# A change to a kernel

A Trainium2 kernel in raw Bass. Each change is traced through the code before it is run; then its result is given, and at the end why.

## The inputs

From the reference program:

~~~python
D_MODEL = 1024
BATCH = 1
SEQ = 256
DEPTH = 2
CHUNK = 64
N_MIXERS = 2
N_ATTN_LAYERS = (DEPTH + 1) // 2
N_REC_LAYERS = DEPTH // 2
N_HEADS = 16
HEAD_DIM = D_MODEL // N_HEADS
LEFT_CHUNKS = 8
BAND_CHUNKS = LEFT_CHUNKS + 1
BAND = BAND_CHUNKS * CHUNK
MAX_REL_DIST = 128
N_REL = 2 * MAX_REL_DIST + 1
NEG_INF = -1e30
D_RNN = D_MODEL
N_RG_BLOCKS = 8
RG_BLOCK = D_RNN // N_RG_BLOCKS
CONV_WIDTH = 4
RG_C = 8.0
D_FF = 4 * D_MODEL
RMS_EPS = 1e-6
DEPTH_2 = 1
HEAD_DIM_2 = 64
ATTN_WIDTH = D_MODEL // 2
N_ATTN_HEADS = ATTN_WIDTH // HEAD_DIM_2
N_KV_HEADS = 2
KV_WIDTH = N_KV_HEADS * HEAD_DIM_2
WINDOW = 128
BLOCK = 128
ROPE_THETA = 500000.0
ROTARY_DIM = HEAD_DIM_2 // 4
POOL_WINDOWS = (2, 4, 8, 16)
N_POOL_GROUPS = len(POOL_WINDOWS)
POOL_WIDTH = D_MODEL // 2
POOL_GROUP_WIDTH = POOL_WIDTH // N_POOL_GROUPS
MIX_WIDTH = ATTN_WIDTH + POOL_WIDTH
IN_WIDTH = ATTN_WIDTH + 2 * KV_WIDTH + POOL_WIDTH
D_FF_2 = 2816
EPS = 1e-6
_drawn_inputs = setup_inputs
def setup_inputs(seed=0):
    out = dict(first_inputs(seed))
    for name, value in second_inputs(seed + 1).items():
        if name != "x":
            out[name + "_2"] = value
    return out
def setup_inputs(seed=0):
    import zlib
    import numpy as np
    out = dict(_drawn_inputs(seed))
    spreads = {}
    factors = {'rec_b_ga': 28.226,
     'rec_b_gx': 8.0,
     'rec_b_o': 4.418,
     'sink_logits_2': 30.501,
     'ffn2_norm_2': 3.067}
    for name, (base, spread) in spreads.items():
        noise = np.random.default_rng([zlib.crc32(name.encode()), seed]).standard_normal(out[name].shape)
        drawn = base * np.exp(spread * noise) if base else spread * noise
        out[name] = jnp.asarray(drawn.astype(out[name].dtype))
    for name, factor in factors.items():
        out[name] = (out[name] * factor).astype(out[name].dtype)
    return out
~~~

## The kernel

This version passes the check below. Parts that the changes do not touch are left out, as marked.

~~~python
from dataclasses import dataclass, field
import numpy as np
import concourse.bass as bass
from concourse import mybir
F32 = mybir.dt.float32
F32R = mybir.dt.float32r
BF16 = mybir.dt.bfloat16
ACT = mybir.ActivationFunctionType
ALU = mybir.AluOpType
P = 128
S = 256
T = S // P
D = 1024
KB = D // P
EPS = 1e-6
HD = 64
# ... lines 17 to 29 left out
RING = 4
RAW = 4
LOOK = RING - 1
HALVED = 3
WARM = 32
HALF = D // 2
# ... lines 36 to 38 left out
L0, M0, L1, M1, F1, X2, F2 = range(7)
SPREAD = {j: i + 1 for i, j in enumerate((L0, L1, F1, X2, F2))}
SCALED = {L1: 1, F1: 2, X2: 3}
@dataclass
class Ffn:
    j: int
    n0: int
    nu: int
# ... lines 47 to 49 left out
    def each(self):
        return self.nu + 1
    @property
    def bufs(self):
        return 3 if self.nu == 1 else 2
    def sums(self, p, i):
        return (self.g0 if self.nu == 1 else 2 * self.g0 - G_NU2) + self.nu * p + i + 1
    def banks(self, p, i):
        b = 4 + 2 * (p % 2 if self.nu == 1 else i)
        return b, b + 1
    def ups(self, p):
        return self.n0 if p == 0 else self.n0 + self.each * p - 1
    def down(self, p):
        return self.n0 + self.each * (p + 2) - 2 if p < self.pairs - 1 else self.n0 + self.each * self.pairs - 1
N_V, N_QK, N_WO = 0, 4, 12
# ... lines 65 to 67 left out
FF1 = Ffn(F1, 92, 2, 11, 32)
# ... lines 69 to 72 left out
def bcast(ap, *dims):
    return bass.AP(tensor=ap.tensor, offset=ap.offset, ap=[list(ap.ap[0])] + [list(d) for d in dims])
# ... lines 75 to 78 left out
def build(nc, A, out):
    def sb(name, shape, dt=F32):
        return nc.alloc_sbuf_tensor(name, shape, dt)[tuple(slice(None) for _ in shape)]
# ... lines 82 to 85 left out
    xT = sb("xT", [P, KB, 2, S], F32R)
    xT_hi, xT_lo = xT[:, :, 0, :], xT[:, :, 1, :]
# ... lines 88 to 110 left out
    bank = [nc.alloc_psum_tensor(f"bank{i}", [P, 512], F32)[:, :] for i in range(8)]
    acc = [[bank[0], bank[1]], [bank[2], bank[3]]]
# ... lines 113 to 129 left out
    hi_done, lo_done, used = sem("hi_done"), sem("lo_done"), sem("used")
# ... lines 131 to 143 left out
    turned, xhi_done, xlo_done = sem("turned"), sem("xhi_done"), sem("xlo_done")
# ... lines 145 to 171 left out
    def ffn_pieces(ups, down, pairs):
        order = [u_src(w, 0) for w in ups]
        for p in range(1, pairs):
            order += [u_src(w, p * 2 * P) for w in ups]
# ... lines 176 to 207 left out
    turn_banks = [[bank[i] for i in {L0: (5, 6, 7, 4), X2: (6, 7, 4, 5)}.get(j, (6, 7, 0, 2))] for j in range(7)]
    MIX_BANK = {0: 0, 1: 2, 4: 0}
    spread_bank = {L0: bank[7], L1: bank[7], F1: bank[1], X2: bank[7], F2: bank[1]}
# ... lines 211 to 225 left out
    def rec_home(p):
        if p < 3:
            return pair(z_hi[:, p, :]), pair(z_lo[:, p, :])
        return blocks(xT_hi, p), blocks(xT_lo, p)
# ... lines 230 to 235 left out
    pc_bank, d_bank, y_bank = [bank[1], bank[3]], [bank[1], bank[3]], [bank[2], bank[1]]
# ... lines 237 to 241 left out
    class Heads:
# ... lines 243 to 252 left out
        def values(self, j, hd):
            n = hd if self.sinks else 2 * j + hd
            return slice(n * HD, (n + 1) * HD)
# ... lines 256 to 259 left out
        def turn_bank(self, j, hd):
            return bank[0 if not self.sinks and hd and j < 5 else 7]
        def pp(self, j, hd):
            return self.homes[-1 if j == self.pairs - 1 else 0][hd]
        def cut(self, t):
            return slice(self.off[t], self.off[t] + self.widths[t])
# ... lines 266 to 272 left out
    def o_home(slot):
        if slot == 0:
            return pair(z_hi[:, 2, :]), pair(z_lo[:, 2, :])
        here = slice(2 * slot, 2 * slot + 2)
        return xT_hi[:, here, :], xT_lo[:, here, :]
    def rms_pair():
        return bcast(rms, [0, 2], [1, S])
    def two(ap):
        return bcast(ap, [0, 2], [1, S])
    def row_bcast(a, n, rows=P):
        return bass.AP(tensor=a.tensor, offset=a.offset, ap=[[0, rows], [1, n]])
    def sync(e):
        def x_part(i):
            here = slice([0, 2 * P, HALF][i], [2 * P, HALF, D][i])
            e.dma_start(h[:, :, here], A["x"].rearrange("(t p) c -> p t c", p=P)[:, :, here]).then_inc(x_in[i], 16)
        x_part(0)
        for n, src in enumerate(pieces):
            if n >= RAW:
                e.wait_ge(lo_done, n - RAW + 1)
            if n in BY_HEAD:
                for i, part in enumerate(src):
# ... lines 294 to 299 left out
            dst = raw[n % RAW].rearrange("p (k c) -> p k c", k=src.shape[1])
            if n == 0:
                e.dma_start(dst[:, 0, 0:HALF], src[:, 0, 0:HALF]).then_inc(landed_left, 16)
                e.dma_start(dst[:, 0, HALF:D], src[:, 0, HALF:D]).then_inc(landed_first[0], 16)
                e.dma_start(dst[:, 1, :], src[:, 1, :]).then_inc(landed[0], 16)
                x_part(1)
            elif n < HALVED:
                e.dma_start(dst[:, 0, :], src[:, 0, :]).then_inc(landed_first[n], 16)
                e.dma_start(dst[:, 1, :], src[:, 1, :]).then_inc(landed[n], 16)
                if n == 1:
                    x_part(2)
            else:
                e.dma_start(dst, src).then_inc(landed[n % RAW], 16)
        right = slice(HALF, D)
# ... lines 314 to 319 left out
    def scalar(e):
        def hi(n):
            e.wait_ge(landed[n % RAW], 16 * (n // RAW + 1 + sum(m <= n and (n - m) % RAW == 0 for m in BY_HEAD)))
            if n >= RING:
                e.wait_ge(used, n - RING + 1)
            e.activation(*by_channel(n, w_hi[n % RING], raw[n % RAW]), ACT.Copy).then_inc(hi_done, 1)
        def hi_part(n, kk):
            here = slice(kk * D, (kk + 1) * D)
            e.wait_ge(landed[n] if kk else landed_first[n], 16)
            e.activation(w_hi[n][:, here], raw[n][:, here], ACT.Copy).then_inc(hi_done if kk else hi_first, 1)
        def hi_half(half):
            here = slice(half * HALF, (half + 1) * HALF)
            e.wait_ge(landed_first[0] if half else landed_left, 16)
            e.activation(w_hi[0][:, here], raw[0][:, here], ACT.Copy).then_inc(hi_first if half else hi_left, 1)
        def x_hi(j, k):
            e.wait_ge(turned, KB * j + k + 1)
            e.activation(xT_hi[:, k, :], turn_banks[j][k % 4][:, 0:S], ACT.Copy,
# ... lines 337 to 346 left out
        def turn(j, later):
            for t in range(T):
                square(j, 0, t)
            for k in range(4):
                x_hi(j, k)
            hi(later)
            for t in range(T):
                square(j, 1, t)
            for k in range(4, KB):
                x_hi(j, k)
        def low_leaves(f, p, i):
            e.wait_ge(used, f.ups(p) + i + 1)
            if f.sums(p, i) > 1:
                e.wait_ge(z_sum, 2 * f.sums(p, i) - 2)
            for b, n in enumerate(f.banks(p, i)):
                e.activation(low[:, b * S:(b + 1) * S], bank[n][:, S:2 * S], ACT.Copy).then_inc(z_low, 1)
# ... lines 363 to 367 left out
        def z_finish(f, p):
            g, s = f.g0 + p, p % f.bufs
            if f.nu == 1 or p:
                low_leaves(f, p, f.nu - 1)
            e.wait_ge(z_f, g + 1)
            if p >= f.bufs:
                e.wait_ge(used, f.down(p - f.bufs) + 1)
            e.activation(z_hi[:, s, :], tmp[f.nu], ACT.Copy).then_inc(zhi_done, 1)
# ... lines 376 to 379 left out
        def feed_forward(f, beside=None):
            if f.nu == 2:
                low_leaves(f, 0, 0)
            if f.j != M1:
                hi(f.n0 + LOOK)
            if f.nu == 2:
                if f.j == F1:
                    normed_squares()
                low_leaves(f, 0, 1)
                hi(f.n0 + 1 + LOOK)
                gate(f, 0)
            z_finish(f, 0)
            if f.j == M1:
                hi(f.n0 + LOOK)
            for p in range(1, f.pairs):
                n = f.ups(p)
# ... lines 396 to 399 left out
                if f.nu == 2:
# ... lines 401 to 404 left out
                if n + f.nu + LOOK < TOTAL:
                    hi(n + f.nu + LOOK)
# ... lines 407 to 413 left out
        def exps(a, j, heads=(0, 1)):
            for hd in heads:
                e.wait_ge(a.sd, 4 * j + 2 * hd + 2)
                c = slice(2 * hd, 2 * hd + 2)
                e.activation(es[:, c], sd[:, c], ACT.Exp).then_inc(a.es, 1)
                e.wait_ge(a.nm, 2 * j + hd + 1)
                for t in range(T):
                    c = 2 * hd + t
                    p_ = a.pp(j, hd)[:, a.cut(t)]
                    ex = e.activation(p_, p_, ACT.Exp, bias=nm[:, c:c + 1], accum_out=sm[:, c:c + 1])
                ex.then_inc(a.ex, 1)
        def scale_weights(a, j, hd):
            e.wait_ge(a.rc, 2 * j + hd + 1)
            for t in range(T):
                c = 2 * hd + t
                p_ = a.pp(j, hd)[:, a.cut(t)]
# ... lines 430 to 437 left out
        def normed_weights(a, j):
            for hd in range(2):
                e.wait_ge(a.nm, 2 * j + hd + 1)
                for t in range(T):
                    c = 2 * hd + t
                    p_ = a.pp(j, hd)[:, a.cut(t)]
# ... lines 444 to 446 left out
        def split_o(a, m):
            e.wait_ge(a.oo, 2 * m + 2)
            if m == 1:
                e.wait_ge(used, N_QK + 8)
            e.activation(o_home(m)[0], blocks(a.q, m), ACT.Copy).then_inc(mix_hi, 1)
        for g, n in enumerate(VEC_ROWS):
# ... lines 453 to 475 left out
        for t in range(T):
            e.wait_ge(v_closed, t + 1)
            e.wait_ge(rstd_done, SPREAD[L0])
            for half in range(2):
                if t and half:
                    e.wait_ge(used, N_V + 4)
# ... lines 482 to 516 left out
        turn(M0, N_WO + 3 + LOOK)
        feed_forward(FM0, bias_hi)
        turn(L1, N_REC - 1 + LOOK)
        def gates(n):
            dst = bank[n % 4]
            e.wait_ge(gates_done, n + 1)
            e.activation(rr[:, n, :], dst[:, 0:S], ACT.Sigmoid, bias=col("b_ga", n)).then_inc(r_done, 1)
            if n >= 4:
                e.wait_ge(bx_done, n // 2 - 1)
            e.activation(ig[n // 2 % 2][:, n % 2, :], dst[:, S:2 * S], ACT.Sigmoid,
# ... lines 527 to 544 left out
        def mixed(p):
            e.wait_ge(o_done, p + 1)
            if p == 3:
                e.wait_ge(used, N_REC + 8)
# ... lines 549 to 581 left out
        hi(FM1.n0)
        turn(M1, FM1.n0 + 1)
        hi(FM1.n0 + 2)
        feed_forward(FM1)
        turn(F1, FF1.n0 - 1 + LOOK)
        feed_forward(FF1)
        turn(X2, N_MIX - 1 + LOOK)
        def pc_leave(t):
            if t == 0:
                e.wait_ge(pc_closed, 1)
            else:
                e.wait_ge(used, N_MIX + 4)
# ... lines 594 to 597 left out
        def pool_split(p, homes):
            e.wait_ge(pool_y, 2 * p + 2)
            if p:
                e.wait_ge(used, N_MIX + 5)
# ... lines 602 to 604 left out
        def o_leaves(j):
# ... lines 606 to 609 left out
            e.activation(xT_hi[:, 4 + j, :], bank[6][:, 0:S] if j else q2[:, 0, :], ACT.Copy).then_inc(mix_hi, 1)
# ... lines 611 to 613 left out
        for t in range(T):
            e.activation(v2[:, t, :], bank[7][:, t * P:(t + 1) * P], ACT.Copy).then_inc(v2_done, 1)
# ... lines 616 to 638 left out
        pool_split(1, [xT_hi[:, 2 + i, :] for i in range(2)])
# ... lines 640 to 645 left out
        hi(FF2.n0)
# ... lines 647 to 655 left out
        hi(FF2.n0 + 1)
        o_leaves(3)
        turn(F2, N_OUT + 3 + LOOK)
# ... lines 659 to 676 left out
    def vector(e):
        def lo(n):
            e.wait_ge(hi_done, n + 1)
            low_, here, high = by_channel(n, w_lo[n % RING], raw[n % RAW], r32(w_hi[n % RING]))
            e.tensor_tensor(low_, here, high, ALU.subtract).then_inc(lo_done, 1)
        def lo_part(n, kk):
            here = slice(kk * D, (kk + 1) * D)
            e.wait_ge(hi_done if kk else hi_first, n + 1)
            e.tensor_tensor(w_lo[n][:, here], raw[n][:, here], r32(w_hi[n][:, here]),
                            ALU.subtract).then_inc(lo_done if kk else lo_first, 1)
        def lo_half(half):
            here = slice(half * HALF, (half + 1) * HALF)
# ... lines 689 to 691 left out
        def add(j, n_next, half, t):
            here = slice(half * HALF, (half + 1) * HALF)
            if (half, t) == (1, 1):
                e.wait_ge(used, n_next)
# ... lines 696 to 700 left out
        def x_lo(j, k):
# ... lines 702 to 705 left out
            e.scalar_tensor_tensor(out=xT_lo[:, k, :], in0=turn_banks[j][k % 4][:, 0:S], scalar=gains[j][:, k:k + 1],
                                   in1=r32(xT_hi[:, k, :]), op0=ALU.mult, op1=ALU.subtract).then_inc(xlo_done, 1)
# ... lines 708 to 712 left out
        def diags(j):
            if j == F1:
# ... lines 715 to 719 left out
        def turn(j, n_next, ahead=LOOK - 1):
            if j in SCALED:
                e.wait_ge(scale_done, SCALED[j])
            for t in range(T):
                add(j, n_next, 0, t)
            for k in range(4):
                x_lo(j, k)
            for t in range(T):
                add(j, n_next, 1, t)
            for k in range(4, KB):
                x_lo(j, k)
            variance(j)
            if j == X2:
                lo(N_MIX + 1)
            lo(n_next + ahead)
            if j in SPREAD and j != F1:
                diags(j)
        def spread(j):
            e.wait_ge(spread_done, SPREAD[j])
            e.tensor_copy(rms, spread_bank[j][:, 0:S]).then_inc(rms_done, 1)
        def sums(f, p, i, t):
            e.wait_ge(used, f.ups(p) + i + 1)
            for b, n in enumerate(f.banks(p, i)):
                e.wait_ge(z_low, 2 * f.sums(p, i) - 1 + b)
                here = slice(b * S, (b + 1) * S)
                e.tensor_tensor(t[:, here], bank[n][:, 0:S], low[:, here], ALU.add).then_inc(z_sum, 1)
# ... lines 746 to 752 left out
        def z_finish(f, p):
            g_, s = f.g0 + p, p % f.bufs
            if f.nu == 1:
# ... lines 756 to 771 left out
        def normed_h():
            e.wait_ge(in_norm_final, 16)
            e.wait_ge(turned, KB * F1 + KB)
            e.wait_ge(rstd_done, SPREAD[F1])
# ... lines 776 to 785 left out
        def feed_forward(f, beside=None):
            if f.nu == 2:
                sums(f, 0, 0, tmp[0])
                if f.j == F1:
                    normed_h()
            if f.j != M1:
                lo(f.n0 + LOOK)
            if f.nu == 2:
                if f.j == F1:
                    normed_variance()
                sums(f, 0, 1, tmp[1])
                lo(f.n0 + 1 + LOOK)
                if f.j == F1:
                    both_rstds()
                    diags(F1)
            if f.nu == 1:
                e.wait_ge(var_done, f.j + 1)
                e.reciprocal(down_scale, var).then_inc(scale_done, 1)
            else:
                spread(f.j)
# ... lines 806 to 808 left out
            if f.j == M1:
                lo(f.n0 + LOOK)
            for p in range(1, f.pairs):
                n = f.ups(p)
# ... lines 813 to 816 left out
                if f.nu == 2:
# ... lines 818 to 821 left out
                if n + f.nu + LOOK < TOTAL and not (f.j == F1 and p == f.pairs - 1):
                    lo(n + f.nu + LOOK)
# ... lines 824 to 830 left out
        def mask_and_max(a, j, hd):
# ... lines 832 to 834 left out
            for t in range(T):
                c = 2 * hd + t
                e.tensor_tensor_reduce(a.pp(j, hd)[:, a.cut(t)], bank[4 + hd][:, a.cut(t)], a.masks(j, hd, t), 1.0, NEG,
                                       ALU.add, ALU.max, mx[:, c:c + 1]).then_inc(a.tm, 1)
            c = slice(2 * hd, 2 * hd + 2)
# ... lines 840 to 850 left out
        def factor(a, j, hd):
            c = slice(2 * hd, 2 * hd + 2)
# ... lines 853 to 860 left out
        def copy_turned(a, j):
# ... lines 862 to 865 left out
            e.tensor_copy(a.pt[0][:, 0:n], bank[7][:, 0:n]).then_inc(a.pt0, 1)
        def keep_o(a, j):
            e.wait_ge(a.pv, j + 1)
            e.wait_ge(a.qklo, a.is_split(j))
            e.tensor_copy(a.q[:, j, :], bank[6][:, 0:S]).then_inc(a.oo, 1)
# ... lines 871 to 906 left out
        def qk_leave(m):
            to = (kT if m % 2 else qT)[:, m // 2 * 2:m // 2 * 2 + 2, :]
            e.wait_ge(used, N_QK + m + 1)
            e.scalar_tensor_tensor(out=to, in0=pair(bank[1 + m % 3]), scalar=1.0 if m % 2 else QSCALE,
# ... lines 911 to 917 left out
        e.tensor_copy(cols, bank[0][:, 0:ncols]).then_inc(cols_done, 1)
        e.wait_ge(cols_done, 1)
        e.wait_ge(turned, 1)
        e.tensor_scalar(xT_hi[:, 0, :], turn_banks[L0][0][:, 0:S], gains[L0][:, 0:1], None, ALU.mult).then_inc(x_first, 1)
# ... lines 922 to 934 left out
        e.tensor_copy(er[0:N_HEADS, FAR:ER], bcast(table[0:N_HEADS, FAR:FAR + 1], [0, ER - FAR])).then_inc(er_far, 1)
# ... lines 936 to 946 left out
        spread(L0)
# ... lines 948 to 1005 left out
        turn(M0, FM0.n0)
        feed_forward(FM0, bias_split)
        turn(L1, N_REC)
        def x_pair(p):
            e.wait_ge(used, N_REC + p + 1)
            e.tensor_tensor(xb[:, 2 * p:2 * p + 2, CONV - 1:], pair(bank[4 + p % 3]), rms_pair(),
# ... lines 1012 to 1021 left out
        def y_pair(p):
            e.wait_ge(used, N_REC + 4 + p + 1)
            e.tensor_tensor(xb[:, 2 * p:2 * p + 2, 0:S], pair(bank[[5, 6, 7, 4][p]]), rms_pair(),
# ... lines 1025 to 1045 left out
        e.tensor_scalar(xb[:, :, 0:CONV - 1], bcast(vec("b_in")[:, 0:1], [1, KB], [0, CONV - 1]), -1.0, None,
                        ALU.mult).then_inc(conv_pad, 1)
        lo(N_REC + 3)
        spread(L1)
# ... lines 1050 to 1094 left out
        lo(FM1.n0)
        turn(M1, FM1.n0, 1)
        lo(FM1.n0 + 2)
        feed_forward(FM1)
        turn(F1, FF1.n0)
        feed_forward(FF1)
        turn(X2, N_MIX)
        def mix_leave(m, dst, scale=1.0):
            e.wait_ge(used, N_MIX + m + 1)
            e.scalar_tensor_tensor(out=dst, in0=pair(bank[MIX_BANK[m]]), scalar=scale, in1=rms_pair(), op0=ALU.mult,
                                   op1=ALU.mult).then_inc(mix_left, 1)
        def rope(n, dst, src, x, c, s_):
# ... lines 1107 to 1110 left out
            e.tensor_tensor(dst, src, c, ALU.mult).then_inc(cos_done, 1)
# ... lines 1112 to 1115 left out
            e.tensor_tensor(dst, dst, x, ALU.add).then_inc(rope_done, 1)
# ... lines 1117 to 1127 left out
        def o_rest(j):
            e.wait_ge(mix_hi, 13 + j)
            e.tensor_tensor(xT_lo[:, 4 + j, :], bank[6][:, 0:S] if j else q2[:, 0, :], r32(xT_hi[:, 4 + j, :]),
                            ALU.subtract).then_inc(mix_lo, 1)
        lo(N_MIX + 3)
        spread(X2)
# ... lines 1134 to 1162 left out
        pool_split(1, *([xx[:, 2 + i, :] for i in range(2)] for xx in (xT_lo, xT_hi)))
# ... lines 1164 to 1178 left out
        lo(FF2.n0)
        o_rest(3)
        lo(FF2.n0 + 1)
        turn(F2, FF2.n0)
        feed_forward(FF2)
        e.wait_ge(in_norm_last, 16)
        e.wait_ge(scale_done, 4)
        for t in range(T):
            for half in range(2):
                if (t, half) == (1, 1):
                    e.wait_ge(used, TOTAL)
                else:
                    e.wait_ge(last_closed, 2 * t + half + 1)
                here = slice(half * HALF, (half + 1) * HALF)
                e.scalar_tensor_tensor(out=h[:, t, here], in0=acc[t][half], scalar=down_scale[:, t:t + 1],
                                       in1=h[:, t, here], op0=ALU.mult, op1=ALU.add).then_inc(last_h, 1)
                if half:
                    e.wait_ge(last_ss, 2 * t + 1)
                    e.tensor_scalar(var[:, t:t + 1], ssq[:, 2 * t:2 * t + 1], 1.0 / D, EPS, ALU.mult,
                                    ALU.add).then_inc(last_var, 1)
                e.wait_ge(last_h, 2 * t + half + 1)
                hn_ = e.tensor_tensor(hn[:, t, here], h[:, t, here], nf[:, here], ALU.mult)
            hn_.then_inc(last_hn, 1)
            e.wait_ge(last_root, t + 1)
            e.reciprocal(rstd[:, t:t + 1], root[:, t:t + 1]).then_inc(last_r, 1)
            e.wait_ge(last_r, t + 1)
            e.wait_ge(last_hn, t + 1)
            e.tensor_scalar(res[:, t, HALF:], hn[:, t, HALF:], rstd[:, t:t + 1], None, ALU.mult).then_inc(last_right, 1)
    def gpsimd(e):
        def rstds(j):
            e.wait_ge(var_done, j + 1)
            e.tensor_tensor(rstd, var, minus_half, ALU.pow).then_inc(rstd_done, 1)
        e.memset(zeros, 0.0).then_inc(consts, 1)
        e.memset(ident, 0.0).then_inc(consts, 1)
        e.wait_ge(consts, 2)
        e.affine_select(out=ident, in_=ident, compare_op=ALU.not_equal, fill=1.0, base=0, pattern=[[-1, P]],
                        channel_multiplier=1).then_inc(consts, 1)
        e.memset(ones, 1.0).then_inc(consts, 1)
        e.memset(minus_half, -0.5).then_inc(consts, 1)
        e.dma_start(table[0:N_HEADS, :], A["rel"]).then_inc(in_rel, 16)
        e.wait_ge(er_near, 1)
        e.wait_ge(er_far, 1)
        e.dma_start(er_dram, er[0:N_HEADS, :]).then_inc(er_out, 16)
        e.wait_ge(consts, 5)
        rstds(L0)
        e.wait_ge(er_out, 16)
        e.dma_start(bias, bass.AP(tensor=er_dram.tensor, offset=0, ap=[[1, P], [ER, N_HEADS], [1, S]])).then_inc(
            in_bias, 16)
        e.wait_ge(in_bias, 16)
        e.memset(bias[0:CHUNK, :, 0:CHUNK], NEG).then_inc(bias_done, 1)
        e.wait_ge(var_done, M0 + 1)
        e.dma_start(gate_w[:, 0], A["w_ga"].rearrange("n c e -> c n e")).then_inc(in_gate_a, 16)
        e.dma_start(gate_w[:, 1], A["w_gx"].rearrange("n c e -> c n e")).then_inc(in_gate_x, 16)
        e.dma_start(pool_w, A["pool_w"].rearrange("n c e -> c n e")).then_inc(in_pool_w, 16)
        e.dma_start(sink, row_bcast(A["sink"], HEADS_2)).then_inc(in_sink, 16)
        e.dma_start(bo_raw, row_bcast(A["b_o"], D)).then_inc(in_b_o, 16)
        rstds(L1)
        def bx(p):
            e.wait_ge(ig_done, 2 * p + 2)
            e.tensor_tensor(blocks(xc, p), blocks(xc, p), ig[p % 2], ALU.mult).then_inc(bx_done, 1)
        def squares(p):
            e.wait_ge(a_done, 2 * p + 2)
            if p >= 2:
                e.wait_ge(m_done, p - 1)
            e.tensor_tensor(sq[p % 2], blocks(rr, p), blocks(rr, p), ALU.mult).then_inc(sq_done, 1)
        for p in range(4):
            bx(p)
        for p in range(4):
            squares(p)
        e.wait_ge(var_done, M1 + 1)
        e.dma_start(nf, row_bcast(A["norm_final"], D)).then_inc(in_norm_final, 16)
        rstds(F1)
        e.wait_ge(hn_var, 1)
        e.tensor_tensor(rstd2, var, minus_half, ALU.pow).then_inc(hn_rstd, 1)
        e.dma_start(cs_t, A["rope"]).then_inc(in_rope, 16)
        e.dma_start(mask2, A["mask2"]).then_inc(in_mask2, 16)
        e.dma_start(pool_m, A["pool_m"]).then_inc(in_pool_m, 16)
        rstds(X2)
        rstds(F2)
        e.dma_start(nf, row_bcast(A["norm_last"], D)).then_inc(in_norm_last, 16)
    def tensor(e):
        def split(n):
            e.wait_ge(hi_done, n + 1)
            e.wait_ge(lo_done, n + 1)
        def u_block(n, k, dst):
            whi = w_hi[n % RING].rearrange("p (k c) -> p k c", k=KB)
# ... lines 1265 to 1273 stand in the diff
        def u_wide(n, k, banks):
            whi = w_hi[n % RING].rearrange("p (k c) -> p k c", k=KB)
            wlo = w_lo[n % RING].rearrange("p (k c) -> p k c", k=KB)
            for b, i in enumerate(banks):
                cut = slice(b * P, (b + 1) * P)
                e.matmul(bank[i], whi[:, k, cut], xT[:, k, :, :].rearrange("p b s -> p (b s)"), start=(k == 0),
                         stop=False, skip_group_check=True)
                last = e.matmul(bank[i][:, 0:S], wlo[:, k, cut], xT_hi[:, k, :], start=False, stop=(k == KB - 1),
                                skip_group_check=True)
            return last
        def u_piece(n, dst, between=None, block=u_block):
            split(n)
            for k in range(KB):
                mm = block(n, k, dst)
                if k == KB - 1:
                    mm.then_inc(used, 1)
                if between and k in between:
                    between[k]()
        def d_part(n, lhs, t, kks, halves, first=False, last=False):
            whi = w_hi[n % RING].rearrange("p (k c) -> p k c", k=2)
            wlo = w_lo[n % RING].rearrange("p (k c) -> p k c", k=2)
            for kk in kks:
                xhi, xlo = lhs(kk, t)
                for x, ws in ((xhi, (whi, wlo)), (xlo, (whi,))):
                    for w in ws:
                        for half in halves:
                            mm = e.matmul(acc[t][half], x, w[:, kk, half * 512:(half + 1) * 512],
                                          start=(first and kk == 0 and x is xhi and w is whi),
                                          stop=(last and kk == 1 and x is xlo), skip_group_check=True)
            return mm
        def d_piece(n, lhs, first=False):
            split(n)
            d_part(n, lhs, 0, (0, 1), (0, 1), first)
            d_part(n, lhs, 1, (0, 1), (0, 1), first).then_inc(used, 1)
        def from_xT(i):
            return lambda kk, t: (xT_hi[:, 2 * i + kk, t * P:(t + 1) * P], xT_lo[:, 2 * i + kk, t * P:(t + 1) * P])
        def from_z(s):
            return lambda kk, t: (z_hi[:, s, kk * S + t * P:kk * S + (t + 1) * P],
                                  z_lo[:, s, kk * S + t * P:kk * S + (t + 1) * P])
        def turn(j, k):
            for t in range(T):
                if j:
                    e.wait_ge(h_added, 4 * (j - 1) + 2 * (k // 4) + t + 1)
                else:
                    e.wait_ge(x_in[min(k // 2, 2)], 16)
                if t == 0 and k >= 4:
                    e.wait_ge(xlo_done, KB * j + k - 3)
                tr = e.transpose(turn_banks[j][k % 4][:, t * P:(t + 1) * P], h[:, t, k * P:(k + 1) * P], ident)
            tr.then_inc(turned, 1)
        def closing(two, j, rest=None):
            n2, lhs2 = two
            split(n2)
            for t in range(T):
                d_part(n2, lhs2, t, (0, 1), (0,), last=True).then_inc(acc_done, 1)
            if rest:
                rest()
                for k in range(4):
                    turn(j, k)
            d_part(n2, lhs2, 0, (0, 1), (1,), last=True).then_inc(acc_done, 1)
            if not rest:
                for k in range(4):
                    turn(j, k)
            d_part(n2, lhs2, 1, (0, 1), (1,), last=True).then_inc(used, 1)
        def closing_tokens(one, two, closed, halves=(0, 1)):
            (n1, lhs1), (n2, lhs2) = one, two
            d_part(n1, lhs1, 1, (0, 1), halves).then_inc(used, 1)
            d_part(n2, lhs2, 1, (0, 1), (0,), last=True).then_inc(closed, 1)
            d_part(n2, lhs2, 1, (0, 1), (1,), last=True).then_inc(used, 1)
        def first_u_piece(j, n, dst, block=u_block):
            split(n)
            for k in range(KB):
                e.wait_ge(xlo_done, KB * j + k + 1)
                mm = block(n, k, dst)
                if k == 1:
                    for i in range(4, KB):
                        turn(j, i)
            mm.then_inc(used, 1)
        def spread(j):
            for t in range(T):
                e.wait_ge(diag_done, 2 * SPREAD[j] - 1 + t)
                sp_ = e.matmul(spread_bank[j][:, t * P:(t + 1) * P], ones[:, 0:P], diag[:, t, :], start=True, stop=True)
            sp_.then_inc(spread_done, 1)
        def feed_forward(f, j_next):
            def ups(p, between=None):
                for i in range(f.nu):
                    before = p - 2 if f.nu == 1 else p - 1
                    if before >= 0:
                        e.wait_ge(z_sum, 2 * f.sums(before, i))
                    u_piece(f.ups(p) + i, f.banks(p, i), between if i == 0 else None, u_wide)
            def z_ready(p):
                e.wait_ge(zhi_done, f.g0 + p + 1)
                e.wait_ge(zlo_done, f.g0 + p + 1)
            first_u_piece(f.j, f.n0, f.banks(0, 0), u_wide)
            for i in range(1, f.nu):
                u_piece(f.n0 + i, f.banks(0, i), None, u_wide)
            for p in range(1, f.pairs - 1):
                ups(p, {7 if f.j == F1 else 4: lambda: spread(f.j)} if p == 1 and f.nu == 2 else None)
                z_ready(p - 1)
                d_piece(f.down(p - 1), from_z((p - 1) % f.bufs), first=(p == 1))
            p = f.pairs - 1
            ups(p)
            one, two = ((f.down(x), from_z(x % f.bufs)) for x in (p - 1, p))
            z_ready(p - 1)
            split(one[0])
            if j_next is None:
                d_part(*one, 0, (0, 1), (0, 1))
                d_part(*one, 1, (0, 1), (0,))
                z_ready(p)
                split(two[0])
                for half in range(2):
                    d_part(*two, 0, (0, 1), (half,), last=True).then_inc(last_closed, 1)
                closing_tokens(one, two, last_closed, (1,))
            else:
                for t, half in ((0, 0), (1, 0), (0, 1)):
                    d_part(*one, t, (0, 1), (half,))
                z_ready(p)
                closing(two, j_next, lambda: d_part(*one, 1, (0, 1), (1,)).then_inc(used, 1))
        def scores(a, j):
            (q_hi, k_hi), (q_lo, k_lo) = qk_home(a, j)
            e.wait_ge(a.qklo, a.is_split(j))
            if j:
                e.wait_ge(a.tm, 4 * j)
            for t in range(T):
                w, tok = a.widths[t], slice(t * P, (t + 1) * P)
                for i, (q, k) in enumerate(((q_hi, k_hi), (q_hi, k_lo), (q_lo, k_hi))):
                    for hd in range(2):
                        r = slice(hd * HD, (hd + 1) * HD)
                        mm = e.matmul(bank[4 + hd][:, a.cut(t)], q[r, tok], k[r, 0:w], start=(i == 0), stop=(i == 2))
                        if (t, i) == (T - 1, 2):
                            mm.then_inc(a.s, 1)
        def turn_weights(a, j, hd):
            e.wait_ge(a.pn, 2 * j + hd + 1)
            dst = a.turn_bank(j, hd)
            if hd and dst is bank[7]:
                e.wait_ge(a.pt0, j + 1)
            elif j:
                e.wait_ge(a.pt0, j)
                e.wait_ge(a.pt1, j)
            for i, (t, kt) in enumerate(a.tiles):
                o = a.off[t] + kt * P
                tr = e.transpose(dst[:, i * P:(i + 1) * P], a.pp(j, hd)[:, o:o + P], ident)
            tr.then_inc(a.tr, 1)
        def apply_normed(a, j):
            e.wait_ge(a.pt0, j + 1)
            e.wait_ge(a.pt1, j + 1)
            if a.sinks and j >= 2:
                e.wait_ge(mix_lo, 12 + j)
            elif j:
                e.wait_ge(a.oo, j)
            for kt in range(T):
                mine = [i for i, (_, kk) in enumerate(a.tiles) if kk == kt]
                here, to = slice(mine[0] * P, (mine[-1] + 1) * P), slice(a.tiles[mine[0]][0] * P, S)
                for hd in range(2):
                    mm = e.matmul(bank[6][hd * HD:(hd + 1) * HD, to], a.v[:, kt, a.values(j, hd)], a.pt[hd][:, here],
                                  start=(kt == 0), stop=(kt == T - 1), skip_group_check=True)
            mm.then_inc(a.pv, 1)
        e.wait_ge(consts, 1)
        for i in range(WARM):
            e.matmul(bank[3][:, 0:P], zeros, zeros, start=True, stop=True)
        e.wait_ge(consts, 3)
        for g in range(2):
            rows = VEC_ROWS[g]
            e.wait_ge(vec_in[g], 16)
            e.transpose(bank[0][:, g * P:g * P + rows], vec_rows[0:rows, g, :], ident[0:rows, 0:rows]).then_inc(
                vec_turned, 1)
        for k in range(2):
            turn(L0, k)
        def v_products(n, kk, halves, x_low, w_low, first):
            x, w = (xT_lo if x_low else xT_hi)[:, 2 * n + kk, :], (w_lo if w_low else w_hi)[n]
            for t in range(T):
                for half in halves:
                    o = kk * D + half * HALF
                    mm = e.matmul(acc[t][half], x[:, t * P:(t + 1) * P], w[:, o:o + HALF], start=first, stop=False,
                                  skip_group_check=True)
            return mm
        def v_part(n, kk, halves, high, low):
            if (n, kk) == (0, 0):
                e.wait_ge(x_first, 1)
            else:
                e.wait_ge(xhi_done, KB * L0 + 2 * n + kk)
            e.wait_ge(*high)
            v_products(n, kk, halves, False, False, (n, kk) == (0, 0))
            e.wait_ge(xlo_done, KB * L0 + 2 * n + kk + 1)
# ... lines 1457 to 1462 left out
        for k in range(2, 4):
            turn(L0, k)
        v_part(0, 1, (0, 1), (hi_done, 1), (lo_done, 1)).then_inc(used, 1)
        for k in range(4, KB):
            turn(L0, k)
        v_part(1, 0, (0, 1), (hi_first, 2), (lo_first, 2))
        v_part(1, 1, (0, 1), (hi_done, 2), (lo_done, 2)).then_inc(used, 1)
        one, two = (N_V + 2, from_xT(2)), (N_V + 3, from_xT(3))
        e.wait_ge(xlo_done, KB * L0 + KB)
        split(N_V + 2)
        d_part(*one, 0, (0, 1), (0, 1))
        split(N_V + 3)
        d_part(*two, 0, (0, 1), (0, 1), last=True).then_inc(v_closed, 1)
        closing_tokens(one, two, v_closed)
        spread(L0)
        def qk_piece(m, steps=()):
            n, dst = N_QK + m, bank[1 + m % 3]
# ... lines 1480 to 1482 left out
            split(n)
            for k in range(KB):
                mm = u_block(n, k, dst)
                if k == KB - 1:
                    mm.then_inc(used, 1)
# ... lines 1488 to 1502 left out
        split(N_WO)
# ... lines 1504 to 1508 left out
        d_part(N_WO, from_z(2), 1, (0, 1), (0, 1), True).then_inc(used, 1)
        apply_normed(a1, 5)
        turn_weights(a1, 6, 0)
        split(N_WO + 1)
# ... lines 1513 to 1516 left out
        d_part(N_WO + 1, from_xT(1), 1, (0, 1), (0, 1)).then_inc(used, 1)
# ... lines 1518 to 1520 left out
        one, two = (N_WO + 2, from_xT(2)), (N_WO + 3, from_xT(3))
        split(N_WO + 2)
# ... lines 1523 to 1527 left out
        d_part(*one, 1, (0, 1), (1,)).then_inc(used, 1)
# ... lines 1529 to 1531 left out
        def gates(n):
            dst = bank[n % 4]
# ... lines 1534 to 1536 left out
            e.matmul(dst[:, 0:S], gate_w[:, 0, n, :], xc[:, n, :], start=True, stop=True)
            e.matmul(dst[:, S:2 * S], gate_w[:, 1, n, :], xc[:, n, :], start=True, stop=True).then_inc(gates_done, 1)
        first_u_piece(L1, N_REC, bank[4])
        u_piece(N_REC + 1, bank[5], {3: lambda: spread(L1)})
        e.wait_ge(in_gate_a, 16)
        e.wait_ge(in_gate_x, 16)
        for m, dst, beside in ((2, bank[6], {1: 0, 6: 2}), (3, bank[4], {6: 4}), (4, bank[5], {6: 6}), (5, bank[6], {})):
            if m >= 3:
                e.wait_ge(x_left, m - 2)
            u_piece(N_REC + m, dst, {k: lambda n=n: (gates(n), gates(n + 1)) for k, n in beside.items()})
        e.wait_ge(rms_done, SPREAD[L1])
        u_piece(N_REC + 6, bank[7])
        e.wait_ge(x_left, 4)
        u_piece(N_REC + 7, bank[4])
# ... lines 1551 to 1553 left out
        for t in range(T):
            for half in range(2):
                r = slice(32 * (2 * t + half), 32 * (2 * t + half) + 2)
                e.matmul(acc[t][half], both[r, :], b_o[r, half * HALF:(half + 1) * HALF], start=True, stop=False,
                         skip_group_check=True)
# ... lines 1559 to 1561 left out
        one, two = (N_RO + 2, from_z(2)), (N_RO + 3, from_xT(3))
        e.wait_ge(mix_lo, 4 + 3)
        split(N_RO + 2)
# ... lines 1565 to 1567 left out
        closing(two, M1, lambda: d_part(*one, 1, (0, 1), (1,)).then_inc(used, 1))
        feed_forward(FM1, F1)
        feed_forward(FF1, X2)
        def pc_part(i, t, kks):
            n = N_MIX + 2 + i
            whi = w_hi[n % RING].rearrange("p (k c) -> p k c", k=4)
            wlo = w_lo[n % RING].rearrange("p (k c) -> p k c", k=4)
            tok = slice(t * P, (t + 1) * P)
            for kk in kks:
                k = 4 * i + kk
                e.matmul(pc_bank[t], xT_hi[:, k, tok], whi[:, kk, :], start=(k == 0), stop=False, skip_group_check=True)
                e.matmul(pc_bank[t], xT_hi[:, k, tok], wlo[:, kk, :], start=False, stop=False, skip_group_check=True)
                mm = e.matmul(pc_bank[t], xT_lo[:, k, tok], whi[:, kk, :], start=False, stop=(k == KB - 1),
                              skip_group_check=True)
            return mm
        def turn_v():
            e.wait_ge(mix_left, 1)
            e.wait_ge(rms_done, SPREAD[X2])
            for t in range(T):
                e.transpose(bank[7][:, t * P:(t + 1) * P], kv[:, S + t * P:S + (t + 1) * P], ident).then_inc(
                    v_turned, 1)
        def pool_means(p):
            e.wait_ge(in_pool_m, 16)
            e.wait_ge(pc_left, 2)
            for i in range(2):
                g = 2 * p + i
                e.matmul(d_bank[p][:, i * S:i * S + BAND1], pcT[:, 0, g * P:(g + 1) * P], pool_m[:, 0, g, 0:BAND1],
                         start=True, stop=False, skip_group_check=True)
                mm = e.matmul(d_bank[p][:, i * S + BAND0:(i + 1) * S], pcT[:, 1, g * P:(g + 1) * P],
                              pool_m[:, 1, g, BAND0:], start=False, stop=True, skip_group_check=True)
            mm.then_inc(pool_d, 1)
# ... lines 1599 to 1604 left out
        first_u_piece(X2, N_MIX, bank[MIX_BANK[0]])
        u_piece(N_MIX + 1, bank[MIX_BANK[1]], {2: lambda: spread(X2), 6: turn_v})
        split(N_MIX + 2)
        pc_part(0, 0, (0, 1))
        pc_part(0, 0, (2, 3))
        pc_part(0, 1, range(4)).then_inc(used, 1)
        scores(a2, 0)
        split(N_MIX + 3)
        pc_part(1, 0, range(4)).then_inc(pc_closed, 1)
        pc_part(1, 1, range(4)).then_inc(used, 1)
# ... lines 1615 to 1619 left out
        u_piece(N_MIX + 4, bank[MIX_BANK[4]], {
# ... lines 1621 to 1625 left out
        split(N_OUT)
# ... lines 1627 to 1632 left out
        d_part(N_OUT, from_z(2), 0, (0, 1), (1,), True).then_inc(used, 1)
        scores(a2, 2)
        split(N_OUT + 1)
# ... lines 1636 to 1639 left out
        d_part(N_OUT + 1, from_xT(1), 1, (0, 1), (1,)).then_inc(used, 1)
        turn_weights(a2, 2, 1)
        e.wait_ge(mix_lo, 14)
        one, two = (N_OUT + 2, from_xT(2)), (N_OUT + 3, from_xT(3))
        split(N_OUT + 2)
# ... lines 1645 to 1651 left out
        d_part(*one, 1, (0, 1), (1,)).then_inc(used, 1)
# ... lines 1653 to 1655 left out
    with nc.Block() as block:
        @block.sync
        def _(e):
            sync(e)
        @block.scalar
        def _(e):
            scalar(e)
        @block.vector
        def _(e):
            vector(e)
        @block.gpsimd
        def _(e):
            gpsimd(e)
        @block.tensor
        def _(e):
            tensor(e)
def shape_constants():
# ... lines 1673 to 1688 left out
    for g, w in enumerate(POOL_WINDOWS):
# ... lines 1690 to 1727 left out
~~~

## The check

Each version is built for the chip and then run in the instruction-level simulator with its race detector on. The run must end, and the outputs must be finite and agree with the reference within bounds. A version can fail by a data race, a semaphore race, a deadlock, NaN or inf, wrong values, a read of memory that it has not written, or a refusal by the build. The simulator fills memory that was never written with NaN and refuses most reads of bytes that still belong to an earlier tile.

## Change 1, to the kernel above

~~~diff
--- before.py
+++ after.py
@@ -1265,9 +1265,8 @@
             wlo = w_lo[n % RING].rearrange("p (k c) -> p k c", k=KB)
             for b in range(2):
                 o, cut = dst[:, b * S:(b + 1) * S], slice(b * P, (b + 1) * P)
-                e.matmul(o, whi[:, k, cut], xT_hi[:, k, :], start=(k == 0 and b == 0), stop=False,
+                e.matmul(bcast(o, [0, 2], [1, S]), whi[:, k, cut], xT[:, k, :, :], start=(k == 0 and b == 0), stop=False,
                          skip_group_check=True)
-                e.matmul(o, whi[:, k, cut], xT_lo[:, k, :], start=False, stop=False, skip_group_check=True)
                 last = e.matmul(o, wlo[:, k, cut], xT_hi[:, k, :], start=False, stop=(k == KB - 1),
                                 skip_group_check=True)
             return last
~~~

### Trace

1. The single hunk is in `u_block(n, k, dst)`. It removes `e.matmul(o, whi..., xT_lo[:, k, :], start=False...)`. The high-weight matmul's moving operand grows from `xT_hi[:, k, :]` to `xT[:, k, :, :]`, and its output becomes `bcast(o, [0, 2], [1, S])`. The `wlo` matmul is unchanged. The buffers touched are `xT`, `w_hi`, and the PSUM banks passed as `dst`. No semaphore, tag or allocation changes.

2. Shapes. `xT` is `[P, KB, 2, S]`, so `xT[:, k, :, :]` is [128, 2, 256]: 512 moving columns, first the 256 of `xT_hi`, then the 256 of `xT_lo`. The output pattern is [[row, 128], [0, 2], [1, 256]]. That also makes 512 columns, but they cover only 256 distinct words, 1 KiB. With b = 0 these are columns 0..255 of the bank, with b = 1 columns 256..511. The Trainium skill's TensorE page allows 512 moving columns, and the output stays in one bank. The partitions come from dim 0. Element counts agree, and `xT` is F32R like the two views that were used before.

3. Are the low halves of `xT` ready when the merged matmul issues? In `first_u_piece`, `e.wait_ge(xlo_done, KB * j + k + 1)` comes before `block(n, k, dst)`. `x_lo` on VectorE reads `xT_hi[:, k, :]` to produce its result, so the high half is ready earlier still. For k = 0 of L1 the count is 8 * j + 1; for k = 7 it is 8 * j + 8. For `qk_piece`, the tensor queue has already passed `e.wait_ge(xlo_done, KB * L0 + KB)`. The old order read high and low between the same waits, so no wait has left with the deleted line.

4. Reuse of `xT` and of the weight slots: `mm.then_inc(used, 1)` hangs on `last`, the `wlo` matmul, which is still the last issued. MATMULs finish in program order by the TensorE page, so `used` still covers the merged one. The stop flag also stays on `last` at k = 7.

5. What does the merged matmul leave for k = 0, b = 0? Its flag is `start=(k == 0 and b == 0)`, which is True. The PSUM page of the Trainium skill describes this flag as clearing the bank's bits and then overwriting with the output data directly. Column c of `o` is named twice, by moving column c (`whi`·`xT_hi`) and by moving column 256 + c (`whi`·`xT_lo`). Both elements belong to the same overwriting instruction. The second replaces the first: word c ends as `whi`·`xT_lo` for k = 0, and `whi`·`xT_hi` is gone. Formerly the first matmul overwrote and a separate one with `start=False` added.

6. Can a later instruction restore the product? The next one is `wlo[:, k, cut]` times `xT_hi` with `start=False`; it adds only the small correction. Then k = 1..7 add their own blocks. The main product of channel block k = 0, one of eight, is missing for output rows of b = 0.

7. The b = 1 half at k = 0 has `start=False`. The b = 0 start cleared the bits of the whole bank, columns 256..511 included. If elements are handled one after another, the first pass overwrites and sets the bit, and the second adds. For k = 1 and k = 7, bits are set and both passes would add. If instead the old contents are read once for the whole instruction, one of the two products is lost everywhere. The Trainium skill does not say how a repeated destination inside one matmul is treated. Either reading leaves step 5 in place.

8. Which results depend on it? `first_u_piece(L1, N_REC, bank[4])`, the `u_piece(N_REC + m, ...)` calls, `qk_piece`, `first_u_piece(X2, N_MIX, ...)` and the `u_piece` calls for `N_MIX + 1` and `N_MIX + 4` use `u_block`. `x_pair` and `mix_leave` read `pair(bank[...])` directly and scale it. Half of the channels of Q, K, the recurrent inputs and the mixer inputs therefore lack one eighth of the contraction, replaced by a rounding remainder. This is far beyond rounding. All words are written, so the values stay finite.

9. `u_wide` is unaffected: it writes high and low products to columns 0..255 and 256..511 and joins them in `sums`. Bank sharing between engines is as before, since the same columns are touched within the same waits.

10. Ranking: the lost k = 0 product is on every schedule and shows as finite wrong values. A build refusal of a zero-step output is possible, but no printed line or stated rule supports it. A pass would need the starting matmul to add its second pass to its first. The forecast is wrong values.

Verdict before the run: it gives wrong values (chance of passing: 13 in 100).

### Result

The version was refused by the build.

~~~text
AssertionError: Matmult output 0 (bank1): the access pattern [[512, 128], [0, 2], [1, 256]] ([step, count] pairs, steps in elements) names some elements more than once. No semaphore wait can go between two writes of one instruction, and bass does not define which of them stays (an accumulating DMA loses additions). Name each element once, or split the instruction into several, each waiting for the one before to complete.
  line 1670, in _: tensor(e)
  line 1491, in tensor: qk_piece(0)
  line 1484, in qk_piece: mm = u_block(n, k, dst)
  line 1268, in u_block: e.matmul(bcast(o, [0, 2], [1, S]), whi[:, k, cut], xT[:, k, :, :], start=(k == 0 and b == 0), stop=False,
~~~

## Why change 1 failed

Another version passed the same check. Against the failing version (the hunks that bear on the fault; 2 others are left out):

~~~diff
--- before.py
+++ after.py
@@ -1265,25 +1265,48 @@
             wlo = w_lo[n % RING].rearrange("p (k c) -> p k c", k=KB)
             for b in range(2):
                 o, cut = dst[:, b * S:(b + 1) * S], slice(b * P, (b + 1) * P)
-                e.matmul(bcast(o, [0, 2], [1, S]), whi[:, k, cut], xT[:, k, :, :], start=(k == 0 and b == 0), stop=False,
+                e.matmul(o, whi[:, k, cut], xT_hi[:, k, :], start=(k == 0 and b == 0), stop=False,
                          skip_group_check=True)
+                e.matmul(o, whi[:, k, cut], xT_lo[:, k, :], start=False, stop=False, skip_group_check=True)
                 last = e.matmul(o, wlo[:, k, cut], xT_hi[:, k, :], start=False, stop=(k == KB - 1),
                                 skip_group_check=True)
             return last
-        def u_wide(n, k, banks):
+        def wide_high(n, k, banks):
             whi = w_hi[n % RING].rearrange("p (k c) -> p k c", k=KB)
+            for b, i in enumerate(banks):
+                e.matmul(bank[i], whi[:, k, b * P:(b + 1) * P], xT[:, k, :, :].rearrange("p b s -> p (b s)"),
+                         start=(k == 0), stop=False, skip_group_check=True)
+        def wide_low(n, k, banks):
             wlo = w_lo[n % RING].rearrange("p (k c) -> p k c", k=KB)
             for b, i in enumerate(banks):
-                cut = slice(b * P, (b + 1) * P)
-                e.matmul(bank[i], whi[:, k, cut], xT[:, k, :, :].rearrange("p b s -> p (b s)"), start=(k == 0),
-                         stop=False, skip_group_check=True)
-                last = e.matmul(bank[i][:, 0:S], wlo[:, k, cut], xT_hi[:, k, :], start=False, stop=(k == KB - 1),
-                                skip_group_check=True)
+                last = e.matmul(bank[i][:, 0:S], wlo[:, k, b * P:(b + 1) * P], xT_hi[:, k, :], start=False,
+                                stop=(k == KB - 1), skip_group_check=True)
             return last
-        def u_piece(n, dst, between=None, block=u_block):
+        def wide_piece(n, banks, inside=None):
+            e.wait_ge(hi_done, n + 1)
+            for k in range(KB):
+                wide_high(n, k, banks)
+            e.wait_ge(lo_done, n + 1)
+            for k in range(KB):
+                mm = wide_low(n, k, banks)
+                if k == KB - 1:
+                    mm.then_inc(used, 1)
+                if inside and k in inside:
+                    inside[k]()
+        def first_wide_piece(j, n, banks):
             split(n)
             for k in range(KB):
-                mm = block(n, k, dst)
+                e.wait_ge(xlo_done, KB * j + k + 1)
+                wide_high(n, k, banks)
+                mm = wide_low(n, k, banks)
+                if k == 1:
+                    for i in range(4, KB):
+                        turn(j, i)
+            mm.then_inc(used, 1)
+        def u_piece(n, dst, between=None):
+            split(n)
+            for k in range(KB):
+                mm = u_block(n, k, dst)
                 if k == KB - 1:
                     mm.then_inc(used, 1)
                 if between and k in between:
~~~

The build stops at `e.matmul(bcast(o, [0, 2], [1, S]), whi[:, k, cut], xT[:, k, :, :], ...)`. `bcast` keeps the partition pair of `o` and appends `[0, 2], [1, 256]`, so with the bank row of 512 elements the output pattern is `[[512, 128], [0, 2], [1, 256]]`. It covers 512 elements per partition but only 256 distinct words, each named twice: once for the column from `xT_hi` and once for the column from `xT_lo`.

The rule comes from the message: one instruction may not name an output element more than once, because no semaphore wait fits between two writes of one instruction and bass does not define which write stays. The refusal therefore depends on the pattern alone, not on values, flags or schedule. It falls on the first traced use, `qk_piece(0)`, with output `bank1`, which agrees with `dst = bank[1 + m % 3]` at m = 0.

The first hunk of the repair cures this: it restores `e.matmul(o, whi[:, k, cut], xT_hi[:, k, :], ...)` followed by `e.matmul(o, whi[:, k, cut], xT_lo[:, k, :], start=False, ...)`. Each instruction names each of its 256 columns once, and the sum is formed by two separate accumulating matmuls. The same hunk also splits the wide product into `wide_high` and `wide_low`, which has no part in the refusal.

On a chip. The build refuses this version, so no program exists and nothing reaches a chip.

The trace in hindsight. Step 2 wrote down the deciding fact, 512 columns that "cover only 256 distinct words", and then checked only the column limit, the bank, the partition dim, the element count and the dtype. It never asked whether an output may repeat an element. Step 10 dismissed the refusal because "no printed line or stated rule supports it", and ranked the lost product first; but a program has to be built before any value can be wrong.

Step 5 presented the second write replacing the first as certain. Its source describes the start flag per instruction, and step 7 admitted that a repeated destination inside one matmul is not covered, so step 5, and the certainty in step 10, claimed too much. The close of step 7 ("Either reading leaves step 5 in place") and the losses stated in steps 6 and 8 rest on the same unsupported claim. No run shows those values.

The printed line sufficed for the pattern: `bcast(o, [0, 2], [1, S])` stands as an output, whereas `rms_pair()` builds the same zero step for an operand that is read, as `in1` in `mix_leave`. The Trainium skill's DMA page also says to name each destination element once while a source may repeat; it speaks of DMA, but it should have raised the weight of a build refusal.

To carry over. When a change puts a zero-step pattern on an instruction's output, count the distinct elements against the total; if any is named twice, expect the build to refuse it, even where the same pattern is fine on an input.
